# A change to a kernel

A Trainium2 kernel in raw Bass. Each change is traced through the code before it is run; then its result is given, and at the end why.

## The inputs

From the reference program:

~~~python
D_MODEL = 1024
BATCH = 1
SEQ = 2048
DEPTH = 2
N_MIXERS = 2
N_GLA = (DEPTH + 1) // 2
N_POOL = DEPTH // 2
GLA_HEADS = 4
GLA_KD = D_MODEL // 2
GLA_VD = D_MODEL
GLA_DK = GLA_KD // GLA_HEADS
GLA_DV = GLA_VD // GLA_HEADS
GLA_GATE_RANK = 16
GLA_GATE_NORMALIZER = 16.0
GLA_CHUNK = 64
GLA_IN = 2 * GLA_KD + 2 * GLA_VD + GLA_GATE_RANK
POOL_EXPAND = 2
POOL_WIDTH = POOL_EXPAND * D_MODEL
POOL_WINDOWS = (2, 4, 8, 16)
POOL_GROUPS = len(POOL_WINDOWS)
POOL_GW = POOL_WIDTH // POOL_GROUPS
DEEPNORM_ALPHA = (2.0 * DEPTH) ** 0.25
DEEPNORM_BETA = (8.0 * DEPTH) ** -0.25
LN_EPS = 1e-5
RMS_EPS = 1e-6
kernel_name = "gla_pool_interleaved_deepnorm"
_drawn_inputs = setup_inputs
def setup_inputs(seed: int = 0) -> dict:
    key = jax.random.key(seed)
    ks = jax.random.split(key, 16)
    f32 = jnp.float32
    nrm = lambda k, s, sc: (jax.random.normal(k, s, f32) * sc)
    return {
        "x": jax.random.normal(ks[0], (BATCH, SEQ, D_MODEL), f32),
        "gla_w_in": nrm(ks[1], (N_GLA, D_MODEL, GLA_IN), D_MODEL ** -0.5),
        "gla_w_gk": nrm(ks[2], (N_GLA, GLA_GATE_RANK, GLA_KD), GLA_GATE_RANK ** -0.5),
        "gla_b_gk": nrm(ks[3], (N_GLA, GLA_KD), 0.02),
        "gla_norm_w": 1.0 + nrm(ks[4], (N_GLA, GLA_DV), 0.02),
        "gla_w_out": nrm(ks[5], (N_GLA, GLA_VD, D_MODEL), GLA_VD ** -0.5 * DEEPNORM_BETA),
        "pool_w_in": nrm(ks[6], (N_POOL, D_MODEL, 2 * POOL_WIDTH), D_MODEL ** -0.5),
        "pool_w_grp": nrm(ks[7], (N_POOL, POOL_GROUPS, POOL_GW, POOL_GW), POOL_GW ** -0.5),
        "pool_b_grp": nrm(ks[8], (N_POOL, POOL_GROUPS, POOL_GW), 0.02),
        "pool_scale": 1.0 + nrm(ks[9], (N_POOL, POOL_WIDTH), 0.02),
        "pool_w_out": nrm(ks[10], (N_POOL, POOL_WIDTH, D_MODEL), POOL_WIDTH ** -0.5 * DEEPNORM_BETA),
        "ln_g": 1.0 + nrm(ks[11], (DEPTH, D_MODEL), 0.02),
        "ln_b": nrm(ks[12], (DEPTH, D_MODEL), 0.02),
    }
def setup_inputs(seed=0):
    import zlib
    import numpy as np
    out = dict(_drawn_inputs(seed))
    spreads = {}
    factors = {'gla_b_gk': 8.0, 'gla_norm_w': 8.0, 'pool_b_grp': 8.0, 'pool_scale': 8.0}
    for name, (base, spread) in spreads.items():
        noise = np.random.default_rng([zlib.crc32(name.encode()), seed]).standard_normal(out[name].shape)
        drawn = base * np.exp(spread * noise) if base else spread * noise
        out[name] = __import__('jax').numpy.asarray(drawn.astype(out[name].dtype))
    for name, factor in factors.items():
        out[name] = (out[name] * factor).astype(out[name].dtype)
    return out
~~~

## The kernel

This version passes the check below. Parts that the changes do not touch are left out, as marked.

~~~python
import concourse.bass as bass
from concourse import mybir
from contextlib import ExitStack
F32 = mybir.dt.float32
F32R = mybir.dt.float32r
I32 = mybir.dt.int32
ALU = mybir.AluOpType
ACT = mybir.ActivationFunctionType
ds = bass.ds
P = 128
SEQ = 2048
D = 1024
# ... lines 13 to 27 left out
GW = POOL_W // GROUPS
GT = GW // P
# ... lines 30 to 35 left out
PRODUCTS = 7
HALF_K = KT // 2
ORDER = (1, 5, 6, 2, 7, 3, 4)
DMA = 16
class Program:
    ROWS = 2
    QKV_LOADS = 5
    def __init__(self, nc, ctx, a):
        self.nc, self.at, self.a = nc, SBUF_START, a
        sems = lambda name, n: [ctx.enter_context(nc.semaphore(f"{name}{i}")) for i in range(n)]
# ... lines 46 to 75 left out
        self.out_hi_at, self.at = self.at, self.at + KT * D * 4
        self.out_lo_at = self.at
        self.out_raw = self.place("a_w_raw", [P, KT, D])
        self.out_loaded, self.ln_loaded = sems("out_loaded", KT // 2), sems("ln_loaded", 1)[0]
        self.at = self.ln_at
        self.b_hi, self.b_lo, self.b_raw = {}, {}, {}
        for j in ORDER:
# ... lines 83 to 88 left out
        self.qkv0_at = self.at
        self.place_qkv(0)
        self.qkv0_end, self.at = self.at, self.qkv0_at
        self.in_raw0 = self.place("in_raw0", [P, 2 * KT, P])
        self.in_end = self.at
# ... lines 94 to 99 stand in the diff
        self.qkv1_at = self.at = self.head_at + self.qkv0_end - self.qkv0_at
        self.place_qkv(1)
        self.qkv_end = self.at
        self.qkv_loaded = sems("qkv_loaded", 2)
        self.fused_stored, self.g_stored, self.x1_stored = (
            sems(n, 2) for n in ("fused_stored", "g_stored", "x1_stored"))
        self.mixed_stored = sems("mixed_stored", 1)[0]
        self.rows_at = SBUF_END - 4 * D * 4
        self.at = self.rows_at
        self.rows = [self.place(f"rows{s}", [P, D]) for s in range(self.ROWS)]
        self.rows_loaded = sems("rows_loaded", self.ROWS)
        self.at = self.rows_at + 2 * D * 4
        self.stage_a, self.stage_b = (self.place(f"m_stage_{n}", [P, 2, 2, P]) for n in "ab")
        self.stage_t = self.place("m_stage_t", [P, 4, 2, P])
        assert self.at <= SBUF_END
        self.mix_raw_at = self.rows_at - 2 * KT * P * 4
        self.at = self.mix_raw_at
        self.pair_raw0 = self.place("pair_raw0", [P, 2 * KT, P])
        self.pair_loaded = sems("pair_loaded", 2)
    def place(self, name, shape, dtype=F32):
        size = 4
        for n in shape[1:]:
            size *= n
        t = self.nc.alloc_sbuf_tensor_at(name, shape, dtype, offset=self.at)
        self.at += (size + 31) // 32 * 32
        return t
# ... lines 126 to 132 left out
    def load_x_pair(self, sp, raw, i):
        for b in range(2):
            sp.dma_start(raw[:, b * KT:(b + 1) * KT, :].rearrange("p (q k) t -> p q (k t)", q=2),
                         self.x_in[i // HALF_K, 2 * b:2 * b + 2, :, i % HALF_K, :].rearrange("q p n -> p q n")
                         ).then_inc(self.in_loaded[i % 2], DMA)
# ... lines 138 to 163 left out
def prepare(nc, p, a):
    IN, ROWS = 4, 2
# ... lines 166 to 169 left out
    PAIR_AT = 23
    OUT_LAG = 2
    p.at = p.in_end
    w_in = [p.place(f"p_in{s}", [P, GW]) for s in range(IN)]
    assert p.at == p.in_end + 2 * KT * P * 4
    w_grp = p.place("p_grp", [P, GT, GW])
# ... lines 176 to 185 stand in the diff
        def sem(name):
            held.append(nc.alloc_semaphore("p_" + name))
            return held[-1]
        in_loaded = [sem(f"in_loaded{s}") for s in range(IN)]
        rows_loaded = [sem(f"rows_loaded{s}") for s in range(ROWS)]
        stored = p.fused_stored
        grp_loaded = [sem(f"grp_loaded{c}") for c in range(GT)]
        b_loaded = {j: sem(f"b_loaded{j}") for j in V_LOADS}
        (g_hi, g_lo, turned, hi, lo, multiplied, copied, x_turned, x_copied, pool_done, ones_in, w_summed,
         b_summed, b_hi_done) = (
            sem(n) for n in ("g_hi", "g_lo", "turned", "hi", "lo", "multiplied", "copied", "x_turned", "x_copied",
                             "pool_done", "ones_in", "w_summed", "b_summed", "b_hi_done"))
# ... lines 198 to 221 left out
        with nc.Block() as block:
            @block.sync
            def _(sp):
                def load_in(n):
                    if n >= IN:
                        sp.wait_ge(turned, n - IN + 1)
                    sp.dma_start(w_in[n % IN][:], src_in[n % KT, :, n // KT * GW:(n // KT + 1) * GW]
                                 ).then_inc(in_loaded[n % IN], DMA)
# ... lines 230 to 244 left out
                def load_first_pair():
                    for s in range(2):
                        sp.wait_ge(p.x_in_stored[s], DMA)
                    p.load_x_pair(sp, p.in_raw0, 0)
                def load_grp(g):
                    for c in range(GT):
                        if g:
                            sp.wait_ge(g_lo, (g - 1) * GT + c + 1)
                        sp.dma_start(w_grp[:, c, :], src_grp[:, g, c, :]).then_inc(grp_loaded[c], DMA)
                def store(n):
                    sp.wait_ge(copied, n + 1)
                    sp.dma_start(p.w_fused[n // KT * GT:(n // KT + 1) * GT, :, n % KT, :].rearrange("m p c -> p m c"),
# ... lines 257 to 281 left out
            def _(pool):
# ... lines 283 to 307 left out
                r = p.in_raw0
                s1, s2, s3, s4 = p.sums
                a11, a12, a21, a22 = (r[:, q * HALF_K:(q + 1) * HALF_K, :] for q in range(4))
                pool.wait_ge(g_lo, GROUPS * GT)
                pool.wait_ge(p.in_loaded[0], 2 * DMA)
                nc.gpsimd.tensor_tensor(s1[:], a21, a22, ALU.add).then_inc(w_summed, 1)
                nc.gpsimd.tensor_tensor(s3[:], a11, a21, ALU.subtract).then_inc(w_summed, 1)
                pool.wait_ge(w_summed, 1)
                nc.gpsimd.tensor_tensor(s2[:], s1[:], a11, ALU.subtract).then_inc(w_summed, 1)
                pool.wait_ge(w_summed, 3)
                nc.gpsimd.tensor_tensor(s4[:], a12, s2[:], ALU.subtract)
            @block.tensor
            def _(pe):
                def turn(n):
                    pe.wait_ge(in_loaded[n % IN], (n // IN + 1) * DMA)
                    if n >= 2:
                        pe.wait_ge(lo, n - 1)
                    for c in range(GT):
# ... lines 326 to 338 left out
                for n in range(TILES):
# ... lines 340 to 344 left out
                    pe.wait_ge(lo, n + 1)
                    if n >= 2:
                        pe.wait_ge(copied, n - 1)
                    for c in range(GT):
                        if n % KT == 0:
                            pe.wait_ge(g_lo, g * GT + c + 1)
                        last = split_product(nc, out_ps[n % 2], t_hi[n % 2][:, c, :], t_lo[n % 2][:, c, :],
                                             grp_hi[g % 2][:, c, :], grp_lo[g % 2][:, c, :], c == 0, c == GT - 1)
                    last.then_inc(multiplied, 1)
            @block.scalar
            def _(act):
                def copy_out(n):
# ... lines 357 to 359 left out
                    nc.scalar.activation(out[n % 2][:], out_ps[n % 2], ACT.Copy).then_inc(copied, 1)
                def grp_part(g, c):
# ... lines 362 to 364 left out
                    nc.scalar.activation(grp_hi[g % 2][:, c, :], w_grp[:, c, :], ACT.Copy).then_inc(g_hi, 1)
                for n in range(TILES):
# ... lines 367 to 369 left out
                    nc.scalar.activation(t_hi[n % 2][:].rearrange("p c d -> p (c d)"), turned_ps[n % 2],
                                         ACT.Copy).then_inc(hi, 1)
                    if n >= OUT_LAG:
                        copy_out(n - OUT_LAG)
                    if n == 0:
                        for c in range(GT):
                            grp_part(0, c)
                    elif 0 <= n % KT - SPLIT_AT < GT and n // KT + 1 < GROUPS:
                        grp_part(n // KT + 1, n % KT - SPLIT_AT)
                    if x_tile(n) is not None:
                        t = x_tile(n)
                        act.wait_ge(x_turned, t + 1)
                        if t >= 2:
                            act.wait_ge(p.x_in_stored[t % 2], t // 2 * DMA)
                        nc.scalar.activation(x_out[t % 2][:], x_ps[t % 2], ACT.Copy).then_inc(x_copied, 1)
                    if n >= FIRST_PART:
# ... lines 386 to 391 stand in the diff
            def _(dve):
                def grp_part(g, c):
                    dve.wait_ge(g_hi, g * GT + c + 1)
                    nc.vector.tensor_tensor(grp_lo[g % 2][:, c, :], w_grp[:, c, :], grp_hi[g % 2][:, c, :].bitcast(F32),
                                            ALU.subtract).then_inc(g_lo, 1)
                for n in range(TILES):
                    dve.wait_ge(hi, n + 1)
                    nc.vector.tensor_tensor(t_lo[n % 2][:].rearrange("p c d -> p (c d)"), turned_ps[n % 2],
                                            t_hi[n % 2][:].rearrange("p c d -> p (c d)").bitcast(F32),
                                            ALU.subtract).then_inc(lo, 1)
                    if n == 0:
                        for c in range(GT):
                            grp_part(0, c)
                        constants(dve)
                    elif 0 <= n % KT - SPLIT_AT < GT and n // KT + 1 < GROUPS:
                        grp_part(n // KT + 1, n % KT - SPLIT_AT)
                    if n >= FIRST_PART:
                        j, rows = part(n)
# ... lines 410 to 415 stand in the diff
def project(nc, p, a):
    V_STEPS = NT // 2
    EPOCH = V_STEPS
    STEPS = 3 * EPOCH
    UNITS = (("g", 0), ("g", 1), ("qk", 0), ("qk", 1), ("g", 2), ("qk", 2), ("qk", 3), ("g", 3))
    STEP_OF = {unit: r for r, unit in enumerate(UNITS)}
    HALF = SEQ // 2
    HALF_CHUNKS = HALF // CHUNK
    POS = {j: n for n, j in enumerate(ORDER)}
# ... lines 425 to 447 left out
    p.at = p.in_end
    raws = [p.in_raw0, p.place("h_raw1", [P, 2 * KT, P])]
    s1, s2, s3, s4 = p.sums
    p.at = p.head_at
    e_q, e_k, sums = (p.place(f"h_{n}", [P, HALF]) for n in ("e_q", "e_k", "sums"))
    rank = p.place("h_rank", [RANK_ROWS, HALF], F32R)
    alt_at = p.at
    k2_out, kn_out = (p.place(f"h_{n}_out", [P, 2, BLK]) for n in ("k2", "kn"))
    c22 = p.place("h_c22", [P, BLK])
    assert p.at == p.qkv_end
    w_hi, w_lo, w_raw = {}, {}, {}
    for j in ORDER:
        w_hi[j] = p.place(f"h_w_hi{j}", [P, HALF_K, P], F32R)
        at = p.at
        w_raw[j] = p.place(f"h_w_raw{j}", [P, HALF_K, P])
        p.at = at
        w_lo[j] = p.place(f"h_w_lo{j}", [P, HALF_K, P], F32R)
    g_at = p.at
    g_main = p.place("h_g_main", [P, 4, BLK])
    u2 = p.place("h_u2", [P, BLK])
# ... lines 468 to 471 left out
    assert p.at <= SBUF_END
    p.at = p.head_at
    rank_w = p.place("h_rank_w", [P, KT, RANK_ROWS], F32R)
    p.at = p.head_at
    v_out = [p.place(f"h_v_out{s}", [P, 2, D]) for s in range(2)]
    assert p.at == alt_at
    g_alt = p.place("h_g_alt", [P, 4, BLK])
    p.at = alt_at
    terms = p.place("h_terms", [P, 4, BLK])
    p.at = g_at
    rows = p.place("h_rows", [P, D])
    x_out = p.place("h_x_out", [P, KT, P])
    p.at = p.qkv_end
# ... lines 485 to 489 left out
    def sem(name):
        held.append(nc.alloc_semaphore("h_" + name))
        return held[-1]
    pair_loaded, g_stored = p.in_loaded, p.g_stored
    q_stored, k_stored, kn_stored = p.q_stored, p.k_stored, p.kn_stored
# ... lines 495 to 506 stand in the diff
            "silu", "normed"))
    w_src = a["gla_w_in"][0].rearrange("(k p) c -> p k c", p=P)
    N1, N2 = slice(0, BLK), slice(BLK, HALF)
    MAIN, ALT = 0, 1
    def kind(i):
# ... lines 512 to 537 left out
    def weights_ready(i, j):
        if j in (1, 2, 4) or i == 0:
            return pair_loaded[i % 2], 2 * (i // 2 + 1) * DMA
        return w_summed, 4 * (i - 1) + {5: 1, 6: 2, 7: 3, 3: 4}[j]
# ... lines 542 to 561 left out
    with nc.Block() as block:
        @block.sync
        def _(sp):
# ... lines 565 to 571 left out
            def load_x(e, n):
                sp.wait_ge(product_mm, 7 * (e * EPOCH - 1) + n + 1)
                sp.dma_start(x_raw[ORDER[n]][:], p.x_in[e - 1, (0, 1, 3, 7, 4, 5, 6)[ORDER[n] - 1]]
# ... lines 575 to 596 left out
            def store_v(i, b):
                if b:
                    sp.wait_ge(u3_added, i + 1)
                    sp.wait_ge(c21_copied, i + 1)
                else:
                    sp.wait_ge(c11_copied, i + 1)
# ... lines 603 to 626 left out
            def load_columns():
                with nc.allow_non_contiguous_dma(reason="small parameter vectors as columns"):
                    for dst, src in ((p.b_gk, a["gla_b_gk"][0].rearrange("(h d) -> d h", d=P)),
# ... lines 630 to 632 left out
                        sp.dma_start(dst[:], src).then_inc(columns, DMA)
# ... lines 634 to 638 left out
            with nc.allow_non_contiguous_dma(reason="16 columns of the gates' first factor"):
                sp.dma_start(rank_raw[:], w_src[:, :, 2 * KD + 2 * VD:2 * KD + 2 * VD + GATE_RANK]
                             ).then_inc(rank_loaded, DMA)
            for i in range(STEPS):
                e = i // EPOCH + 1
                for n in range(-1, PRODUCTS - 1):
# ... lines 645 to 652 left out
                    if n == 0 and i + 2 < STEPS:
                        sp.wait_ge(w_lo_done, parts_to(i, PRODUCTS - 1))
                        sp.wait_ge(w_hi_done, PRODUCTS * (i + 1))
                        if i:
                            sp.wait_ge(w_summed, 4 * i)
# ... lines 658 to 689 left out
                    if i == STEPS - 1 and n == 0:
                        sp.wait_ge(w_lo_done, parts_to(i, PRODUCTS - 1))
                        sp.wait_ge(w_summed, 4 * i)
# ... lines 693 to 700 left out
                    if i == STEPS - 1 and n >= 1:
                        sp.wait_ge(product_mm, PRODUCTS * i + n + 1)
# ... lines 703 to 707 left out
        def _(pe):
            def free(i, j):
                o = i - 2
                if j == 1 and o >= 0:
                    if kind(o) == "v":
                        pe.wait_ge(c11_copied, o + 1)
# ... lines 714 to 719 left out
                elif j in (6, 2):
                    pe.wait_ge(seeded, i + 1)
                elif j == 7:
                    pe.wait_ge(u2_copied, i + 1)
                elif j == 3:
                    pe.wait_ge(p5_copied, i + 1)
                elif j == 4:
                    pe.wait_ge(u3_added, i + 1)
            def product(i, n):
                j = ORDER[n]
                e = i // EPOCH
                if native(i, n):
                    pe.wait_ge(w_hi_done, PRODUCTS * i + n + 1)
                    pe.wait_ge(x_loaded[n], e * DMA)
                else:
                    pe.wait_ge(w_lo_done, parts_to(i, n))
                    if e and i % EPOCH == 0 or native(i - 1, n):
                        pe.wait_ge(x_lo_done, turns_to(e, n))
                if n == 0 and i < 2:
                    nc.tensor.matmul(bank(i, 6), w_hi[1][:, 0, :], x_hi[1][:, 0, :], start=True, stop=True)
                free(i, j)
                opens = j in (1, 5)
                for k in range(HALF_K):
                    if native(i, n):
                        last = nc.tensor.matmul(shaped(i, bank(i, j)), w_raw[j][:, k, :], moving(i, x_raw[j], k),
                                                start=opens and k == 0, stop=k == HALF_K - 1, skip_group_check=True)
                        continue
                    last = split_product(nc, shaped(i, bank(i, j)), w_hi[j][:, k, :], w_lo[j][:, k, :],
                                         moving(i, x_hi[j], k), moving(i, x_lo[j], k), opens and k == 0, k == HALF_K - 1)
                last.then_inc(product_mm, 1)
            def rank_rows(i):
                half = i // EPOCH - 1
                pe.wait_ge(rank_lo, 3 * (half + 1))
                pe.wait_ge(x_lo_done, turns_to(half + 1, POS[2]))
                if half:
                    pe.wait_ge(kn_copied, 2 * HEADS * half)
                for n, parts in enumerate((((1, 0), (2, HALF_K)), ((1, 0), (5, 0), (3, HALF_K)))):
                    count = 0
                    for j, first in parts:
                        if j in (5, 3):
                            pe.wait_ge(x_lo_done, turns_to(half + 1, POS[j]))
# ... lines 761 to 802 left out
        def _(act):
            def hi_part(i, n):
                if i >= STEPS:
                    return
                act.wait_ge(*weights_ready(i, ORDER[n]))
                if i:
                    act.wait_ge(product_mm, PRODUCTS * (i - 1) + n + 1)
                parts = w_raw if native(i, n) else w_hi
                nc.scalar.activation(parts[ORDER[n]][:], weights(i, ORDER[n]), ACT.Copy).then_inc(w_hi_done, 1)
            def turn_hi(e, n):
                j = ORDER[n]
                act.wait_ge(x_loaded[n], e * DMA)
                act.wait_ge(product_mm, PRODUCTS * (e * EPOCH - 1) + n + 1)
                nc.scalar.activation(x_hi[j][:], x_raw[j][:], ACT.Copy).then_inc(x_hi_done, 1)
# ... lines 817 to 826 left out
            def seed(i):
                o = i - 2
                act.wait_ge(product_mm, PRODUCTS * i + 1)
                if o >= 0:
                    if kind(o) == "v":
                        act.wait_ge(c21_copied, o + 1)
# ... lines 833 to 836 left out
                nc.scalar.activation(bank(i, 6), bank(i, 1), ACT.Copy).then_inc(seeded, 1)
            def copy_u2(i):
                act.wait_ge(product_mm, PRODUCTS * i + POS[6] + 1)
# ... lines 840 to 855 left out
                nc.scalar.activation(dst, bank(i, 6), ACT.Copy).then_inc(u2_copied, 1)
            def copy_p5(i):
                act.wait_ge(product_mm, PRODUCTS * i + POS[5] + 1)
# ... lines 859 to 871 left out
                nc.scalar.activation(dst, bank(i, 5), ACT.Copy).then_inc(p5_copied, 1)
            def copy_c11(i):
                act.wait_ge(product_mm, PRODUCTS * i + POS[2] + 1)
                nc.scalar.activation(v_out[i % 2][:, 0, N1], bank(i, 2), ACT.Copy).then_inc(c11_copied, 1)
            def copy_c21(i):
                act.wait_ge(product_mm, PRODUCTS * i + POS[4] + 1)
                nc.scalar.activation(v_out[i % 2][:, 1, N1], bank(i, 4), ACT.Copy).then_inc(c21_copied, 1)
            def copy_x(u):
# ... lines 880 to 882 left out
                nc.scalar.activation(x_out[:].rearrange("p k t -> p (k t)"), gk_ps, ACT.Copy).then_inc(x_copied, 1)
            def rank_parts(half):
# ... lines 885 to 890 left out
                for r in range(3):
                    nc.scalar.activation(rank_w[:, :, r * PAIR_ROWS:r * PAIR_ROWS + GATE_RANK], rank_raw[:], ACT.Copy
                                         ).then_inc(rank_hi, 1)
            def rank_round(half):
                for n in range(2):
# ... lines 896 to 898 left out
                    nc.scalar.activation(rank[:, n * BLK:(n + 1) * BLK], p.ps[0:RANK_ROWS, 6 + n, :], ACT.Copy
                                         ).then_inc(rank_rounded, 1)
            def gk_part(m):
                act.wait_ge(gk_loaded, (m + 1) * (RANK_ROWS // GATE_RANK) * DMA)
                act.wait_ge(gk_mm, 2 * m)
                nc.scalar.activation(w_gk[:], w_gk_raw[:], ACT.Copy).then_inc(gk_hi, 1)
            def log_abs(m):
# ... lines 906 to 908 left out
                act.wait_ge(columns, 4 * DMA)
# ... lines 910 to 925 left out
            def copy_keys(m):
# ... lines 927 to 929 left out
                for n in range(2):
                    act.wait_ge(turned, 2 * m + n + 1)
                    nc.scalar.activation(kn_of(m)[:, n, :], p.ps[:, 6 + n, :], ACT.Copy).then_inc(kn_copied, 1)
            def silu_of(m):
                i, g = step_of("g", m), gates(m)
                nc.scalar.preload_act_table_set("silu_and_others")
                act.wait_ge(product_mm, PRODUCTS * (i + 1))
# ... lines 937 to 948 left out
            def last_silu(part):
                i = STEPS - 1
                if part == 0:
                    nc.scalar.preload_act_table_set("silu_and_others")
                    act.wait_ge(product_mm, PRODUCTS * i + POS[2] + 1)
                    nc.scalar.activation(g_main[:, 0, :], bank(i, 1), ACT.Silu).then_inc(silu, 1)
                elif part == 1:
                    act.wait_ge(u3_added, i + 1)
                    nc.scalar.activation(g_main[:, 3, :], g_main[:, 3, :], ACT.Silu)
                else:
                    act.wait_ge(c12_added, i + 1)
# ... lines 960 to 966 stand in the diff
                    if n == -1:
                        if 1 <= i <= V_STEPS:
                            copy_c21(i - 1)
                        if i % EPOCH == 1 and i > V_STEPS:
                            rank_round(i // EPOCH - 1)
                    elif n == 0:
# ... lines 973 to 1010 left out
        def _(pool):
            def sums_read(i, j):
                if native(i - 1, POS[j]):
                    pool.wait_ge(w_hi_done, PRODUCTS * (i - 1) + POS[j] + 1)
                else:
                    pool.wait_ge(w_lo_done, parts_to(i - 1, POS[j]))
            def weight_sums(i):
# ... lines 1018 to 1020 left out
                nc.gpsimd.tensor_tensor(s1[:], a21, a22, ALU.add).then_inc(w_summed, 1)
                pool.wait_ge(w_summed, 4 * (i - 1) + 1)
                sums_read(i, 6)
                nc.gpsimd.tensor_tensor(s2[:], s1[:], a11, ALU.subtract).then_inc(w_summed, 1)
                sums_read(i, 7)
                nc.gpsimd.tensor_tensor(s3[:], a11, a21, ALU.subtract).then_inc(w_summed, 1)
                sums_read(i, 3)
                pool.wait_ge(w_summed, 4 * (i - 1) + 2)
                nc.gpsimd.tensor_tensor(s4[:], a12, s2[:], ALU.subtract).then_inc(w_summed, 1)
# ... lines 1030 to 1032 left out
        def _(dve):
            def lo_part(i, n):
                if i >= STEPS or native(i, n):
                    return
                j = ORDER[n]
                dve.wait_ge(w_hi_done, PRODUCTS * i + n + 1)
                nc.vector.tensor_tensor(w_lo[j][:], weights(i, j), w_hi[j][:].bitcast(F32), ALU.subtract
                                        ).then_inc(w_lo_done, 1)
            def turn_lo(e, n):
                j = ORDER[n]
                dve.wait_ge(x_hi_done, turns_to(e, n))
                if n in NATIVE:
                    dve.wait_ge(product_mm, PRODUCTS * e * EPOCH + n + 1)
                nc.vector.tensor_tensor(x_lo[j][:], x_raw[j][:], x_hi[j][:].bitcast(F32), ALU.subtract
                                        ).then_inc(x_lo_done, 1)
            def add_u3(i):
# ... lines 1049 to 1052 left out
                dve.wait_ge(product_mm, PRODUCTS * i + POS[7] + 1)
                dve.wait_ge(p5_copied, i + 1)
                nc.vector.tensor_tensor(dst, bank(i, 7), dst, ALU.add).then_inc(u3_added, 1)
            def add_c12(i):
# ... lines 1057 to 1060 left out
                dve.wait_ge(product_mm, PRODUCTS * i + POS[3] + 1)
                dve.wait_ge(u2_copied, i + 1)
# ... lines 1063 to 1095 left out
            def log_min(m):
# ... lines 1097 to 1099 left out
                dve.wait_ge(columns, 4 * DMA)
# ... lines 1101 to 1120 left out
            def queries(m):
                i = step_of("qk", m)
                dve.wait_ge(q_exp, m + 1)
                for n, src in enumerate((bank(i, 1), u2[:])):
                    if n == 0:
                        dve.wait_ge(product_mm, PRODUCTS * i + POS[2] + 1)
# ... lines 1127 to 1133 left out
            def keys_of(m, n):
# ... lines 1135 to 1139 left out
                if m == LAST:
                    dve.wait_ge(product_mm, PRODUCTS * (STEPS - 1) + 1)
                if n:
                    dve.wait_ge(u3_added, i + 1)
                else:
                    dve.wait_ge(product_mm, PRODUCTS * (i + 1))
# ... lines 1146 to 1155 left out
                nc.vector.tensor_tensor(ends[:, :, :, 0, :], k2[:, :, :, 0, :],
                                        second.to_broadcast([P, 1, HALF_K, CHUNK]), ALU.mult).then_inc(k_done[n], 1)
            def norm_of(m):
                g = gates(m)
                dve.wait_ge(silu, 3 * m + 3)
                dve.wait_ge(columns, 4 * DMA)
# ... lines 1162 to 1168 stand in the diff
            for i in range(STEPS):
                for n in range(-1, PRODUCTS - 1):
                    if n == -1:
                        if i % EPOCH == 1 and i > V_STEPS:
                            rank_round(i // EPOCH - 1)
                    elif n == 4:
# ... lines 1175 to 1207 left out
def attend_and_norm(nc, p, a, phase):
    ln_g, ln_b, raw, ln_loaded = p.ln_g, p.ln_b, p.out_raw, p.ln_loaded
    p.at = p.out_hi_at
    w_hi = p.place("a_w_hi", [P, KT, D], F32R)
    assert p.at == p.out_lo_at
    w_lo = p.place("a_w_lo", [P, KT, D], F32R)
    q, k, k2, kn, v, in_loaded = p.q, p.k, p.k2, p.kn, p.v, p.qkv_loaded
# ... lines 1215 to 1218 left out
    kn_hi, kn_lo = ([p.place(f"a_kn_{n}{s}", [P, KD], F32R) for s in range(2)] for n in ("hi", "lo"))
# ... lines 1220 to 1223 left out
    p.at = square_at
    sum_hi, sum_lo = p.place("a_sum_hi", [P, KD], F32R), p.place("a_sum_lo", [P, KD], F32R)
    p.at = sum_at
    rms = p.place("a_rms", [P, HEADS, P])
    gated = p.place("a_gated", [P, VD])
    assert p.at == p.qkv0_at
    p.at = p.qkv0_end
# ... lines 1231 to 1234 left out
    assert p.at == p.qkv1_at
    p.at = p.qkv_end
# ... lines 1237 to 1244 left out
    p.at = p.mix_raw_at
    v_hi0, v_lo0, v_hi1, v_lo1 = (p.place(f"a_v_{n}", [P, VD], F32R) for n in ("hi0", "lo0", "hi1", "lo1"))
    v_hi, v_lo = [v_hi0, v_hi1], [v_lo0, v_lo1]
    p.at = p.out_end
    stage_rows = [p.place("a_stage_rows0", [P, 2, 2 * P])]
    assert p.at <= p.mix_raw_at
    p.at = p.keep_at
    stage_rows.append(p.place("a_stage_rows1", [P, 2, 2 * P]))
    stage_a, stage_b, stage_t = p.stage_a, p.stage_b, p.stage_t
    sem = lambda name: phase.enter_context(nc.semaphore("a_" + name))
# ... lines 1255 to 1261 left out
    (w_hi_done, w_lo_done, zeroed, scored, masked, kv_mm, states, o_mm, squared, summed, rms_mid, rms_done, o_read,
     gated_done, o_hi_done, o_lo_done, y_mm, y_read, stats_done, moments_done, rstd_done, shifted, normed,
     out_done, kv_hi_done, kv_lo_done, sum_hi_done, sum_lo_done) = (
        sem(n) for n in (
            "w_hi_done", "w_lo_done", "zeroed", "scored", "masked", "kv_mm", "states", "o_mm", "squared", "summed",
# ... lines 1267 to 1298 left out
    def sync(sp, load_first, load_second):
# ... lines 1300 to 1323 left out
        def step(t, s, lag, pair, c=None):
# ... lines 1325 to 1333 left out
            if static and t == NT:
                sp.wait_ge(o_mm, NT)
                sp.wait_ge(kv_mm, NT - 1)
                p.load_pair(sp, p.pair_raw0, GT, 0)
# ... lines 1338 to 1368 left out
    def tensor(pe):
# ... lines 1370 to 1376 left out
        def y_half(t, s, half, lag, c):
# ... lines 1378 to 1381 left out
            for kt in range(KT):
                if isinstance(t, int) and t == LAG:
                    pe.wait_ge(w_lo_done, half * KT + kt + 1)
                if half == 0 and kt == KT // 4 and has(t, lag, 1):
                    mean(t, c)
                last = split_product(nc, y_ps[half], o_hi[s][:, kt, :], o_lo[s][:, kt, :],
                                     w_hi[:, kt, half * BLK:(half + 1) * BLK],
                                     w_lo[:, kt, half * BLK:(half + 1) * BLK], kt == 0, kt == KT - 1)
            last.then_inc(y_mm, 1)
        def y_last(s):
            pe.wait_ge(o_lo_done, NT)
            for part in range(4):
                for half in range(2):
                    if part == 0:
                        pe.wait_ge(y_read, (NT - 1) * 2 - 1 + half)
                    for kt in range(part * 2, part * 2 + 2):
                        last = split_product(nc, y_ps[half], o_hi[s][:, kt, :], o_lo[s][:, kt, :],
                                             w_hi[:, kt, half * BLK:(half + 1) * BLK],
                                             w_lo[:, kt, half * BLK:(half + 1) * BLK], kt == 0, kt == KT - 1)
# ... lines 1401 to 1441 left out
        def step(t, s, lag, pair, c=None):
# ... lines 1443 to 1446 left out
            if attends:
                pe.wait_ge(in_loaded[s], (pair + 1) * (p.QKV_LOADS * DMA))
# ... lines 1449 to 1479 left out
    def scalar(act):
        def kv_parts(t, s, pair, lag):
            act.wait_ge(in_loaded[s], (pair + 1) * (p.QKV_LOADS * DMA))
            if lag >= 2:
                act.wait_ge(kv_mm, t - 1)
            nc.scalar.activation(kn_hi[s][:], kn[s][:], ACT.Copy).then_inc(kv_hi_done, 1)
            nc.scalar.activation(v_hi[s][:], v[s][:], ACT.Copy).then_inc(kv_hi_done, 1)
        def w_parts(t, parts):
            if isinstance(t, int) and t in parts:
                for n in range(*parts[t]):
                    kt, cols = n % KT, slice(n // KT * BLK, (n // KT + 1) * BLK)
                    act.wait_ge(p.out_loaded[kt // 2], DMA)
                    nc.scalar.activation(w_hi[:, kt, cols], raw[:, kt, cols], ACT.Copy).then_inc(w_hi_done, 1)
# ... lines 1493 to 1507 left out
        def copy_stage(c, r):
# ... lines 1509 to 1514 left out
            nc.scalar.activation(stage[:].rearrange("p h k t -> p (h k t)"), sum_ps, ACT.Copy).then_inc(st_copied, 1)
        kv_parts(0, 0, 0, 0)
        nc.scalar.preload_act_table_set("natural_log_exp_and_others")
        def sum_part(t):
            act.wait_ge(summed_squares, t)
            nc.scalar.activation(sum_hi[:], square_sum[:], ACT.Copy).then_inc(sum_hi_done, 1)
        def step(t, s, lag, pair, c=None):
# ... lines 1522 to 1527 left out
            if has(t, lag, 1):
# ... lines 1529 to 1538 left out
                nc.scalar.activation(o_hi[1 - s][:].rearrange("p k c -> p (k c)"), gated[:], ACT.Copy
# ... lines 1540 to 1585 left out
    def vector(dve):
# ... lines 1587 to 1627 left out
        def kv_parts(t, s):
            if isinstance(t, int) and t == 1:
                dve.wait_ge(p.g_stored[0], 6 * 4 * DMA)
            for i, (raw_rows, hi, lo) in enumerate(((kn, kn_hi, kn_lo), (v, v_hi, v_lo))):
# ... lines 1632 to 1637 left out
        def w_parts(t, parts):
            if isinstance(t, int) and t in parts:
                for n in range(*parts[t]):
                    kt, cols = n % KT, slice(n // KT * BLK, (n // KT + 1) * BLK)
                    dve.wait_ge(w_hi_done, n + 1)
                    nc.vector.tensor_tensor(w_lo[:, kt, cols], raw[:, kt, cols], w_hi[:, kt, cols].bitcast(F32),
                                            ALU.subtract).then_inc(w_lo_done, 1)
# ... lines 1645 to 1715 left out
def pool_mix_and_out(nc, p, a, out_dram, phase):
# ... lines 1717 to 1732 left out
    x_hi, x_lo, x_raw, w_hi, w_lo = {}, {}, {}, {}, {}
# ... lines 1734 to 1736 left out
        at = p.at
        x_lo[j] = p.place(f"m_x_lo{j}", [P, HALF_K, BLK], F32R)
        p.at = at
        x_raw[j] = p.place(f"m_x_raw{j}", [P, HALF_K, BLK])
    def place_w(j):
        w_hi[j], w_lo[j] = (p.place(f"m_w_{n}{j}", [P, HALF_K, P], F32R) for n in ("hi", "lo"))
    p.at = p.mix_at
# ... lines 1744 to 1749 left out
    p.at = p.out_hi_at
# ... lines 1751 to 1759 left out
    p.at = p.scores_at
# ... lines 1761 to 1764 left out
    p.at = p.kn_at
# ... lines 1766 to 1770 left out
    p.at = p.qkv0_end
# ... lines 1772 to 1781 left out
    p.at = shared_at
    first_raw = p.place("m_first_raw", [P, HALF_K, BLK])
    p.at = shared_at
    res = [p.place(f"m_res{s}", [P, 2, D]) for s in range(3)]
    assert p.at <= p.mix_raw_at
    p.at = p.rows_at
# ... lines 1788 to 1790 left out
    p.at = p.rows_at
    out_rows = p.place("m_out_rows", [P, 2, D])
    out_terms = p.place("m_out_terms", [P, 4, BLK])
    p.at = p.rows_at
    ahead = [p.place(f"m_ahead{n}", [P, HALF_K, BLK]) for n in range(PRELOADED)]
    p.at = p.rows_at
    ln_g, ln_b = p.place("m_ln_g", [P, D]), p.place("m_ln_b", [P, D])
    sem = lambda name: phase.enter_context(nc.semaphore("m_" + name))
# ... lines 1799 to 1869 left out
    def load_first(sp, n):
        sp.dma_start((ahead[0], ahead[1], first_raw)[n][:], p.x_terms[0, ORDER[n] - 1]).then_inc(x_loaded[n], DMA)
    def load_second(sp):
        p.load_pair(sp, raw[1], TILES[1], 1)
    def sync(sp, y_begun, y_ended, store_last):
# ... lines 1875 to 1899 left out
        def load_stage_rows(t):
            if t:
                sp.wait_ge(stage_turned, 2 * t)
            else:
                for n in range(PRELOADED):
                    sp.wait_ge(x_lo_done, turns_to(0, n))
# ... lines 1906 to 1917 left out
        def load_out_rows(c):
            if c:
                sp.wait_ge(out_summed, 4 * c)
            else:
                for n in range(PRELOADED):
                    sp.wait_ge(x_lo_done, turns_to(1, n))
# ... lines 1924 to 1939 left out
        def load_res(i):
            s = res_at(i)
            if i == MIX:
                sp.wait_ge(x_lo_done, turns_to(2, 0))
# ... lines 1944 to 1969 left out
        for i in range(STEPS):
            s, o, c = set_of(i), i - 1, i - FIRST_CHUNK
            if i and follows(o):
                sp.wait_ge(product_mm, 7 * o + PRODUCTS)
                load_x(epoch(i), PRODUCTS - 1)
            if i != MT and s + 2 < SETS:
                for n in (0, 3, 6):
                    sp.wait_ge(w_lo_done, parts_to(s, n))
                sp.wait_ge(w_summed, 4 * s + 4)
# ... lines 1979 to 1997 left out
            if i in (FIRST_OUT_CHUNK + OUT_CHUNKS + 2, MIX + 2):
                e = epoch(i) + 1
                for n in range(PRELOADED):
                    sp.wait_ge(x_lo_done, turns_to(e - 1, n))
# ... lines 2002 to 2004 left out
            if i == SECOND:
                for n in range(PRELOADED):
                    sp.wait_ge(x_lo_done, turns_to(3, n))
# ... lines 2008 to 2015 left out
            if follows(i):
                for n in range(PRELOADED, 5):
                    sp.wait_ge(product_mm, 7 * i + n + 1)
# ... lines 2019 to 2023 left out
            if follows(i):
                sp.wait_ge(product_mm, 7 * i + 6)
# ... lines 2026 to 2033 left out
    def tensor(pe, banks_read, y_banks_read):
# ... lines 2035 to 2048 left out
        def free(i, j):
            o = i - 2
            if j == 1 and o >= 0:
                pe.wait_ge(*((c11_copied, o + 1) if o < MIX else added(o, 3)))
            elif j == 5 and o >= 0:
                pe.wait_ge(*((c12_added, o + 1) if o < MIX else added(o, 5)))
            elif j in (6, 2):
                pe.wait_ge(seeded, i + 1)
            elif j == 7:
                pe.wait_ge(*((u2_copied, i + 1) if i < MIX else added(i, 2)))
            elif j == 3:
                pe.wait_ge(*((p5_copied, i + 1) if i < MIX else added(i, 1)))
            elif j == 4:
                pe.wait_ge(*((u3_added, i + 1) if i < MIX else added(i, 4)))
        def operands(i, n):
# ... lines 2064 to 2068 left out
            pe.wait_ge(w_lo_done, parts_to(s, n))
            if follows(i - 1) or follows(i - 2):
                pe.wait_ge(x_lo_done, turns_to(e, n))
        def product(i, n):
# ... lines 2073 to 2085 left out
            last.then_inc(product_mm, 1)
# ... lines 2087 to 2094 left out
    def scalar(act, y_ended, last_rstd, last_scale, ended):
        def hi_part(s, n):
            if not parted(s, n):
                return
            act.wait_ge(*weights_ready(s, ORDER[n]))
            if s:
                act.wait_ge(product_mm, 7 * (first_step(s) - 1) + n + 1)
            nc.scalar.activation(w_hi[ORDER[n]][:], weights(s, ORDER[n]), ACT.Copy).then_inc(w_hi_done, 1)
# ... lines 2103 to 2105 left out
        def turn_hi(e, n):
            j = ORDER[n]
            act.wait_ge(x_loaded[n], (e + 1) * DMA)
            if e:
                act.wait_ge(product_mm, 7 * LAST_OF_EPOCH[e] + n + 1)
            nc.scalar.activation(x_hi[j][:], loaded(e, n), ACT.Copy).then_inc(x_hi_done, 1)
# ... lines 2112 to 2132 left out
        for i in range(STEPS):
            o, mixes = i - 1, i < MIX
            if 0 <= o < MIX:
                act.wait_ge(product_mm, 7 * o + PRODUCTS)
# ... lines 2137 to 2145 left out
            act.wait_ge(product_mm, 7 * i + 1)
# ... lines 2147 to 2150 left out
            nc.scalar.activation(bank(i, 6), bank(i, 1), ACT.Copy).then_inc(seeded, 1)
# ... lines 2152 to 2157 left out
            if mixes:
                act.wait_ge(product_mm, 7 * i + POS[5] + 1)
                if i >= 2:
                    act.wait_ge(mixed, i - 1)
                elif i == 0:
                    act.wait_ge(x_lo_done, turns_to(0, 2))
                nc.scalar.activation(z[i % 2][:, N2], bank(i, 5), ACT.Copy).then_inc(p5_copied, 1)
# ... lines 2165 to 2167 left out
            if mixes:
                act.wait_ge(product_mm, 7 * i + POS[6] + 1)
# ... lines 2170 to 2172 left out
                nc.scalar.activation(u2[:], bank(i, 6), ACT.Identity, scale=p.scale[:, m:m + 1]).then_inc(u2_copied, 1)
# ... lines 2174 to 2202 left out
            if mixes:
                act.wait_ge(product_mm, 7 * i + POS[2] + 1)
# ... lines 2205 to 2209 left out
                nc.scalar.activation(h_in[:, PAD:PAD + BLK], bank(i, 2), ACT.Identity, scale=p.scale[:, m:m + 1]
                                     ).then_inc(c11_copied, 1)
        for b in range(2):
            norm_rstd(STEPS - 1, b)
    def gpsimd(pool):
        def sums_read(s, j):
            if s:
                if parted(s - 1, POS[j]):
                    pool.wait_ge(w_lo_done, parts_to(s - 1, POS[j]))
                if native(first_step(s) - 1, POS[j]):
                    pool.wait_ge(product_mm, 7 * (first_step(s) - 1) + POS[j] + 1)
        def weight_sums(s):
# ... lines 2222 to 2224 left out
            nc.gpsimd.tensor_tensor(s1[:], a21, a22, ALU.add).then_inc(w_summed, 1)
            pool.wait_ge(w_summed, 4 * s + 1)
            sums_read(s, 6)
            nc.gpsimd.tensor_tensor(s2[:], s1[:], a11, ALU.subtract).then_inc(w_summed, 1)
            sums_read(s, 7)
            nc.gpsimd.tensor_tensor(s3[:], a11, a21, ALU.subtract).then_inc(w_summed, 1)
            sums_read(s, 3)
            pool.wait_ge(w_summed, 4 * s + 2)
            nc.gpsimd.tensor_tensor(s4[:], a12, s2[:], ALU.subtract).then_inc(w_summed, 1)
# ... lines 2234 to 2265 left out
    def vector(dve, before_last_end, last_residual, last_shift, last_end):
        def lo_part(s, n):
# ... lines 2268 to 2270 left out
            dve.wait_ge(w_hi_done, parts_to(s, n))
            nc.vector.tensor_tensor(w_lo[j][:], weights(s, j), w_hi[j][:].bitcast(F32), ALU.subtract
                                    ).then_inc(w_lo_done, 1)
# ... lines 2274 to 2276 left out
        def turn_lo(e, n):
            j = ORDER[n]
            dve.wait_ge(x_hi_done, turns_to(e, n))
            if n in NATIVE:
                dve.wait_ge(product_mm, 7 * (LAST_OF_EPOCH[e] + 1) + n + 1)
            nc.vector.tensor_tensor(x_lo[j][:], loaded(e, n), x_hi[j][:].bitcast(F32),
                                    ALU.subtract).then_inc(x_lo_done, 1)
# ... lines 2284 to 2510 left out
~~~

## The check

Each version is built for the chip and then run in the instruction-level simulator with its race detector on. The run must end, and the outputs must be finite and agree with the reference within bounds. A version can fail by a data race, a semaphore race, a deadlock, NaN or inf, wrong values, a read of memory that it has not written, or a refusal by the build. The simulator fills memory that was never written with NaN and refuses most reads of bytes that still belong to an earlier tile.

## Change 1, to the kernel above

~~~diff
--- before.py
+++ after.py
@@ -94,6 +94,7 @@
         self.at = self.in_end + 2 * KT * P * 4
         self.sums = [self.place(f"h_s{n}", [P, HALF_K, P]) for n in range(1, 5)]
         self.in_loaded = sems("in_loaded", 2)
+        self.w_hi_done, self.w_lo_done = (sems(n, 1)[0] for n in ("in_hi_done", "in_lo_done"))
         self.x_in_stored = sems("x_in_stored", 2)
         self.q_stored, self.k_stored, self.kn_stored = (sems(n, 1)[0] for n in ("q_stored", "k_stored", "kn_stored"))
         self.head_at = self.in_end + 2 * KT * P * 4 + 4 * HALF_K * P * 4
@@ -176,10 +177,14 @@
     out = [p.place(f"p_out{s}", [P, GW]) for s in range(2)]
     x_out = [p.place(f"p_x{s}", [P, KT, P]) for s in range(2)]
     rows = [p.place(f"p_rows{s}", [P, D]) for s in range(ROWS)]
+    t_hi = [p.place(f"p_t_hi{s}", [P, GT, P], F32R) for s in range(2)]
+    t_lo = [p.place("p_t_lo0", [P, GT, P], F32R)]
+    assert p.at <= p.qkv_end
+    p.at = p.qkv_end
+    first_hi, first_lo = (p.place(f"p_first_{n}", [P, HALF_K, P], F32R) for n in ("hi", "lo"))
     grp_hi = [p.place(f"p_grp_hi{s}", [P, GT, GW], F32R) for s in range(2)]
     grp_lo = [p.place(f"p_grp_lo{s}", [P, GT, GW], F32R) for s in range(2)]
-    t_hi = [p.place(f"p_t_hi{s}", [P, GT, P], F32R) for s in range(2)]
-    t_lo = [p.place(f"p_t_lo{s}", [P, GT, P], F32R) for s in range(2)]
+    t_lo.append(p.place("p_t_lo1", [P, GT, P], F32R))
     assert p.at <= SBUF_END
     with ExitStack():
         held = []
@@ -386,6 +391,8 @@
                         j, rows = part(n)
                         act.wait_ge(b_summed, V_PARTS[j])
                         nc.scalar.activation(p.b_hi[j][:, rows, :], p.b_raw[j][:, rows, :], ACT.Copy).then_inc(b_hi_done, 1)
+                act.wait_ge(p.in_loaded[0], 2 * DMA)
+                nc.scalar.activation(first_hi[:], p.in_raw0[:, 0:HALF_K, :], ACT.Copy).then_inc(p.w_hi_done, 1)
                 for n in range(TILES - OUT_LAG, TILES):
                     copy_out(n)
             @block.vector
@@ -410,6 +417,9 @@
                         dve.wait_ge(b_hi_done, n - FIRST_PART + 1)
                         nc.vector.tensor_tensor(p.b_lo[j][:, rows, :], p.b_raw[j][:, rows, :],
                                                 p.b_hi[j][:, rows, :].bitcast(F32), ALU.subtract)
+                dve.wait_ge(p.w_hi_done, 1)
+                nc.vector.tensor_tensor(first_lo[:], p.in_raw0[:, 0:HALF_K, :], first_hi[:].bitcast(F32), ALU.subtract
+                                        ).then_inc(p.w_lo_done, 1)
         for s in held:
             nc.gpsimd.sem_clear(s)
             nc.release_semaphore(s)
@@ -495,12 +505,13 @@
     x_loaded = [sem(f"x_loaded{n}") for n in range(PRODUCTS)]
     v_stored = [sem(f"v_stored{s}") for s in range(2)]
     k_mid, k_done = ([sem(f"{name}{n}") for n in range(2)] for name in ("k_mid", "k_done"))
-    (columns, w_summed, w_hi_done, w_lo_done, x_hi_done, x_lo_done, product_mm, seeded, p5_copied, u2_copied, c11_copied, c21_copied,
+    w_hi_done, w_lo_done = p.w_hi_done, p.w_lo_done
+    (columns, w_summed, x_hi_done, x_lo_done, product_mm, seeded, p5_copied, u2_copied, c11_copied, c21_copied,
      u3_added, c12_added, rows_loaded, x_turned, x_copied, x_stored, x_summed, terms_stored, rank_loaded, rank_hi, rank_lo, rank_mm,
      rank_rounded, rank_ready, gk_loaded, gk_hi, gk_lo, gk_mm, ln_done, chain, scanned, sums_ready, q_exp, exps_ready, ends_ready, q_done,
      turned, kn_copied, silu, normed) = (
         sem(n) for n in (
-            "columns", "w_summed", "w_hi_done", "w_lo_done", "x_hi_done", "x_lo_done", "product_mm", "seeded", "p5_copied",
+            "columns", "w_summed", "x_hi_done", "x_lo_done", "product_mm", "seeded", "p5_copied",
             "u2_copied", "c11_copied", "c21_copied", "u3_added", "c12_added", "rows_loaded", "x_turned", "x_copied", "x_stored", "x_summed", "terms_stored",
             "rank_loaded", "rank_hi", "rank_lo", "rank_mm", "rank_rounded", "rank_ready", "gk_loaded", "gk_hi", "gk_lo",
             "gk_mm", "ln_done", "chain", "scanned", "sums_ready", "q_exp", "exps_ready", "ends_ready", "q_done", "turned", "kn_copied",
@@ -960,7 +971,7 @@
                     nc.scalar.activation(g_main[:, 1, :], g_main[:, 1, :], ACT.Silu).then_inc(silu, 1)
                     act.wait_ge(product_mm, PRODUCTS * STEPS)
                     nc.scalar.activation(g_main[:, 2, :], bank(i, 4), ACT.Silu).then_inc(silu, 1)
-            for n in range(PRODUCTS):
+            for n in range(1, PRODUCTS):
                 hi_part(0, n)
             for i in range(STEPS):
                 for n in range(-1, PRODUCTS - 1):
@@ -1162,7 +1173,7 @@
                 for j in range(2):
                     nc.vector.tensor_scalar(g[:, 2 * j:2 * j + 2, :], g[:, 2 * j:2 * j + 2, :], p.norm_w[:, j:j + 1], None,
                                             ALU.mult).then_inc(normed, 1)
-            for n in range(PRODUCTS):
+            for n in range(1, PRODUCTS):
                 lo_part(0, n)
             x_terms(0, 0)
             x_terms(0, 1)
~~~

### Trace

1. The hunks, in order.
- Program: two semaphores `in_hi_done0` and `in_lo_done0`, kept as `self.w_hi_done` and `self.w_lo_done`.
- `prepare` layout: `t_hi` and `t_lo0` move directly behind `rows`; an assert against `p.qkv_end`; `first_hi`, `first_lo` at `p.qkv_end`; then `grp_hi`, `grp_lo`, `t_lo1`.
- `prepare` scalar: a wait on `p.in_loaded[0]` and a copy into `first_hi`, before the last two `copy_out`.
- `prepare` vector: a wait on `p.w_hi_done`, then a subtract into `first_lo`.
- `project`: the two semaphores are taken from `p`, and both names leave the unpacked tuple and the string list.
- `project` scalar and vector: the start loops run from 1 instead of 0.

2. Do the two semaphores reach every phase? `sems(n, 1)[0]` enters them on `ctx`, as `x_in_stored` is. `prepare` clears only `held`, and they are not in it, so a value of 1 survives into `project`. In `project` the tuple loses two names and the string list loses the same two at the same position. The remaining order is kept. The live count in `project` is unchanged, and it is two higher in the other phases against 256 in hardware. No sum of all names can be formed, because several lists are left out.

3. Does the new assert hold? Behind `w_grp`, `p.at` is `in_end + 8192 + 8192`, which is `head_at`: `2 * KT * P * 4` = 8192 and `4 * HALF_K * P * 4` = 8192. From there `out` takes 2 x 2048 = 4096, `x_out` 2 x 4096 = 8192, `rows` 8192, `t_hi` 2 x 2048 = 4096 and `t_lo0` 2048. The sum is 26624.

The distance to `qkv_end` comes from `project`: `e_q`, `e_k`, `sums` are 3 x 4096 = 12288, `rank` 4096, `k2_out` and `kn_out` 2 x 4096 = 8192, `c22` 2048. That is 26624 too, and `assert p.at == p.qkv_end` fixes it. The new assert holds with equality.

4. Does the rest stay below `SBUF_END`? Beyond `qkv_end` come `first_hi` and `first_lo` 4096, `grp_hi` 16384, `grp_lo` 16384, `t_lo1` 2048, in all 38912. Before the change the end was `head_at` + 61440 = `qkv_end` + 34816, so the growth is 4096.

The bound comes from `project`: seven pairs of `w_hi` and `w_lo` take 7 x 4096 = 28672, `g_main` 8192, `u2` 2048. That is 38912 again, and those tensors are built in the passing version. The new end is the end of `u2`, so it fits.

5. Are the bytes of `first_hi` and `first_lo` the ones that `project` reads? `project` places `h_w_hi1` first behind `qkv_end`, since `ORDER[0]` is 1. Its size is 4 x 128 x 4 = 2048. `h_w_raw1` and `h_w_lo1` both start at `qkv_end + 2048`. `first_hi` is at `qkv_end` and `first_lo` at +2048, with the same shape and dtype. The names differ, the bytes agree, and they are written before the read, so they hold neither NaN fill nor another tile's data.

6. Is the content right? `weights(0, 1)` stands on left-out lines. The pool block names `r[:, 0:HALF_K, :]` as `a11`. The sums `a21 + a22`, `s1 - a11`, `a11 - a21`, `a12 - s2` are those of a seven-product scheme; with `{5: 1, 6: 2, 7: 3, 3: 4}`, product 1 is left with one of the plain blocks. `weights_ready(0, 1)` gives `pair_loaded[0], 2 * DMA`, and `load_x_pair` for pair 0 fills `in_raw0`. That product 1 takes `a11` is the natural reading, though the defining line is unseen.

7. Could step 0, product 0 be native, so that `w_raw[1]` is wanted instead? `native` is left out. `product` waits for `x_loaded[n]` at `e * DMA` when native, which for e = 0 would be no wait at all, while `load_x` refers to `x_in[e - 1]` and starts at e = 1. The scheme only makes sense with native steps from epoch 1, and the stray `matmul` on `w_hi[1]` at i < 2 also expects `w_hi[1]` filled. Hence `parts_to(0, 0)` is 1.

8. Can the scalar wait hang `prepare`? The last two `copy_out`, tiles 30 and 31, now stand behind `act.wait_ge(p.in_loaded[0], 2 * DMA)`. A cycle arises only if the sync queue issues `load_first_pair` behind `store(30)` or `store(31)`, which wait for `copied` at 31 or 32.

The call site is left out. `PAIR_AT = 23` is the printed constant for it, with 4 x 8 = 32 tiles. By tile 23 a store needs at most about `copied` 24, and the scalar loop has reached 30 by its end, since `copy_out(n - OUT_LAG)` covers tiles 0 to 29. The inner waits are `x_in_stored[s]` at `DMA`, met by the first two `x_out` stores, whose copies are in the loop. The tensor engine's last tile waits for `copied` 30, which is counted inside the loop. No cycle appears with the load at 23.

9. Vector side: `dve.wait_ge(p.w_hi_done, 1)` is met by the scalar copy, which needs nothing from the vector queue after tile 31. The wait orders the read of `first_hi` across engines and carries the load's arrival in `in_raw0` with it. The gpsimd reads of `in_raw0` are reads against reads. Both new operands start at partition 0 in SBUF, so the Trainium skill's held-quadrant hazard for two SBUF inputs does not arise.

10. Do the moved `prepare` tensors collide? All are placed in sequence, and `first_hi`, `first_lo` lie between `t_lo0` and `grp_hi` without overlap. The DMA-fed and DMA-stored ones, `out`, `x_out`, `rows`, keep their addresses, so a late store meets the same later writers as before.

11. Is the phase boundary ordered? Formerly `hi_part(0, 0)` wrote `qkv_end` after waiting only for `pair_loaded[0]`, while in `prepare` that address (`head_at` + 26624) lay inside `p_grp_hi`, 20480 to 36864, which the tensor engine reads up to tile 31. No semaphore ordered those, so the block's end must do so in the version that passes. The same boundary orders the `held` clears and the new overlaps of `h_w_hi5` and others with `p_grp_hi`.

12. Counts in `project`. After `prepare`, `w_hi_done` = 1 and `w_lo_done` = 1. Product 0 waits for `w_lo_done` >= 1: met, and through the vector's own wait `first_hi` is ordered too. n = 1: `hi_part` raises `w_hi_done` to 2, and `lo_part` waits for `PRODUCTS * 0 + 1 + 1` = 2. After n = 6 both are 7. `load` of pair 2 waits for `w_hi_done` >= 7 and `parts_to(0, 6)`: unchanged. i = 1, n = 0: `hi_part` waits for `product_mm` >= 1 before it overwrites `w_hi[1]`, so the read after the new write is safe. Middle and last steps keep the same totals. Each semaphore has one incrementing engine in both phases, so no other increment can meet a wait.

13. Could something in `project` write `qkv_end` before product 0? Lines 485 to 489 place tensors there that are not printed. In the passing version they would have overlapped `w_hi[1]` at the same time, but an early write followed by `hi_part(0, 0)` would formerly have been repaired and now would not. The printed start-up writers include `rank_raw` and `x_terms`; `rank_raw` is needed much later than step 0, so it cannot share bytes with `w_hi[1]`. This remains a small residue.

14. Weighing: no fault found. The riskiest access is the tensor engine's read of `w_hi[1]` and `w_lo[1]` under other names than they were written. It is closed by the equal offsets in step 5 and by `pe.wait_ge(w_lo_done, parts_to(i, n))`. The scalar wait of step 8 is second, resting on `PAIR_AT = 23`. The forecast is a pass.

Verdict before the run: it passes the check (chance of passing: 90 in 100).

### Result

The version read memory that it had not written, or went out of bounds.

~~~text
RuntimeError: Attempt to read data for sbuf tensor h_w_hi1_1590 (id: 94) accessed memory that's potentially conflicting with
  - p_first_hi_122 (line 124, 
~~~

## Trying a fix

The message, cut after "(line 124, ", says that a read of `h_w_hi1_1590` (id 94) met bytes still belonging to `p_first_hi_122`; line 124 stands with the latter. Change 1 writes `first_hi` at `qkv_end` in `prepare` and skips `hi_part(0, 0)`. `project` places another tensor, `h_w_hi1`, on the same 2048 bytes, and its first reader is the tensor engine at step 0, with nothing written through that name. Equal offsets are not enough, because ownership follows the tensor. `p_first_lo` and `h_w_lo1` at `qkv_end + 2048` have the same slip, set off by starting the `lo_part` loop at 1. Both phases need one shared pair of tensors. Placing it in `Program`, as `in_raw0` is, keeps the early split, whereas restoring the calls would undo the change.

~~~diff
--- before.py
+++ after.py
@@ -102,4 +102,6 @@
         self.place_qkv(1)
         self.qkv_end = self.at
+        self.in_first_hi, self.in_first_lo = (
+            self.place(f"in_first_{n}", [P, HALF_K, P], F32R) for n in ("hi", "lo"))
         self.qkv_loaded = sems("qkv_loaded", 2)
         self.fused_stored, self.g_stored, self.x1_stored = (
@@ -181,6 +183,6 @@
     t_lo = [p.place("p_t_lo0", [P, GT, P], F32R)]
     assert p.at <= p.qkv_end
-    p.at = p.qkv_end
-    first_hi, first_lo = (p.place(f"p_first_{n}", [P, HALF_K, P], F32R) for n in ("hi", "lo"))
+    first_hi, first_lo = p.in_first_hi, p.in_first_lo
+    p.at = p.qkv_end + 2 * HALF_K * P * 4
     grp_hi = [p.place(f"p_grp_hi{s}", [P, GT, GW], F32R) for s in range(2)]
     grp_lo = [p.place(f"p_grp_lo{s}", [P, GT, GW], F32R) for s in range(2)]
@@ -466,6 +468,8 @@
     c22 = p.place("h_c22", [P, BLK])
     assert p.at == p.qkv_end
-    w_hi, w_lo, w_raw = {}, {}, {}
-    for j in ORDER:
+    w_hi, w_lo, w_raw = {1: p.in_first_hi}, {1: p.in_first_lo}, {}
+    p.at += HALF_K * P * 4
+    w_raw[1] = p.place("h_w_raw1", [P, HALF_K, P])
+    for j in ORDER[1:]:
         w_hi[j] = p.place(f"h_w_hi{j}", [P, HALF_K, P], F32R)
         at = p.at
~~~

`prepare` writes the very tensors that product 0 reads, so both halves have a matching owner. The addresses stay: 2048 for the high part and 2048 for `h_w_raw1` over the low part, then six pairs, so `g_at` remains `qkv_end + 28672`. No semaphore count changes. The remaining risk is a left-out tensor over the low part before product 0, or a left-out `weights(0, 1)` that differs from the first block; both look unlikely. Chance of passing: 87 in 100.

The patched version passed the check.

The pass confirms that one shared pair of tensors satisfies the ownership check, and that the outputs agree with the reference. Addresses, writes and waits are those of the failing version, so the patch quiets the check while the program does the same; it was not run on a chip. It gives up no overlap and no part of the change. The mend of the low halves was not run alone.

## Why change 1 failed

The deciding rule is the check's own statement that the simulator refuses most reads of bytes that still belong to an earlier tile. Before the change, `hi_part(0, 0)` and `lo_part(0, 0)` wrote both halves in `project` under the names that product 0 reads. By the code's addresses and waits, a chip would likely have read the right, ordered bytes in the failing version too; that was not run.

The trace in hindsight. Step 5 went wrong. It found the differing names and closed with "The names differ, the bytes agree, and they are written before the read, so they hold neither NaN fill nor another tile's data". Equal address was taken for equal ownership, without testing the stated refusal of bytes that still belong to an earlier tile. Step 14 rests on the same mistake: it calls the read under other names "closed by the equal offsets in step 5".

The printed code showed the safe pattern: `prepare` and `project` share `p.in_raw0` and `p.sums` as one handle.

Step 11 is loose. By its own offsets, 26624 lies in `p_grp_hi0` (20480 to 28672), which groups 0 and 2 use, so the tensor engine last reads it at tile 23, not 31. Its "No semaphore ordered those" is unsupported: `copy_out(31)` stands before `hi_part(0, 0)` on the scalar queue and must wait for the tensor engine's last product, though its wait is on a left-out line. The guesses of steps 6 and 7 are supported: the patched version agrees with the reference while product 1 of step 0 takes its weights from `a11`, split into halves. The byte sums of steps 3 and 4 recount correctly.

To carry over. When a change moves a buffer's first write into an earlier phase, check that the later phase reads through the very tensor that was written; most reads through a second tensor at the same address, with nothing yet written through that tensor, are refused by this simulator even when bytes and order agree.
